# A change to a kernel

A Trainium2 kernel in Tile for eight cores. Each change is traced through the code before it is run; then its result is given, and at the end why.

## The inputs

From the reference program:

~~~python
D_MODEL = 1024
BATCH = 1
SEQ = 512
DEPTH = 2
CHUNK = 64
Q_BLOCK = 128
MEM_LEN = 256
BRANCH_D = D_MODEL // 2
N_BRANCH = 3
CONV_D = BRANCH_D
CONV_K = 31
DIFF_HEADS = 4
DIFF_DH = D_MODEL // 16
DIFF_VD = 2 * DIFF_DH
DIFF_D = DIFF_HEADS * DIFF_VD
GMLP_D = BRANCH_D
GMLP_GROUPS = 4
GMLP_GD = GMLP_D // GMLP_GROUPS
GMLP_CHUNK = 128
N_REL_BUCKETS = 32
REL_MAX_DIST = 128
XATTN_HEADS = 4
XATTN_DH = D_MODEL // 8
XATTN_D = XATTN_HEADS * XATTN_DH
D_FF = 2816
FFN_K = 3
EPS = 1e-6
NEG_INF = -1e30
COL_A = 2 * CONV_D
COL_QK = DIFF_HEADS * 2 * DIFF_DH
COL_V = DIFF_D
COL_C = 2 * GMLP_D
COL_G = N_BRANCH * D_MODEL
IN_COLS = COL_A + 2 * COL_QK + COL_V + COL_C + COL_G
SPLITS = (COL_A, COL_A + COL_QK, COL_A + 2 * COL_QK, COL_A + 2 * COL_QK + COL_V, COL_A + 2 * COL_QK + COL_V + COL_C)
kernel_name = 'hybrid_chunk_causal_encoder'
~~~

The reference program's inputs, by name, type and shape, before any split over the cores:

~~~text
x: bfloat16 [1, 512, 1024]
mem: bfloat16 [1, 256, 1024]
rel_bias: bfloat16 [32, 4]
norm_mix_g: bfloat16 [2, 1024]
w_in: bfloat16 [2, 1024, 6656]
gate_b: bfloat16 [2, 3, 1024]
conv_w: bfloat16 [2, 31, 512]
conv_b: bfloat16 [2, 512]
conv_ln_g: bfloat16 [2, 512]
conv_ln_b: bfloat16 [2, 512]
lam_q1: bfloat16 [2, 64]
lam_k1: bfloat16 [2, 64]
lam_q2: bfloat16 [2, 64]
lam_k2: bfloat16 [2, 64]
subln_g: bfloat16 [2, 128]
gmlp_ln_g: bfloat16 [2, 512]
gmlp_ln_b: bfloat16 [2, 512]
w_s: bfloat16 [2, 4, 128, 128]
b_s: bfloat16 [2, 4, 128]
w_br: bfloat16 [2, 3, 512, 1024]
w_out: bfloat16 [2, 1024, 1024]
norm_xattn_g: bfloat16 [2, 1024]
norm_mem_g: bfloat16 [2, 1024]
w_xq: bfloat16 [2, 1024, 512]
w_xkv: bfloat16 [2, 1024, 1024]
w_xo: bfloat16 [2, 512, 1024]
norm_ffn_g: bfloat16 [2, 1024]
w_up: bfloat16 [2, 1024, 5632]
ffn_conv_w: bfloat16 [2, 3, 5632]
ffn_conv_b: bfloat16 [2, 5632]
w_down: bfloat16 [2, 2816, 1024]
norm_final_g: bfloat16 [1024]
~~~

## The kernel

This version passes the check below. Parts that the changes do not touch are left out, as marked.

~~~python
import math
from contextlib import ExitStack
import numpy as np
import ml_dtypes
from concourse import mybir
import concourse.bass as bass
BF = mybir.dt.bfloat16
F32 = mybir.dt.float32
FH = mybir.dt.float16
AF = mybir.ActivationFunctionType
ALU = mybir.AluOpType
AX = mybir.AxisListType
G = [list(range(8))]
DEPTH = 2
EPS = 1e-6
# ... lines 16 to 31 left out
def kernel(tc, ins, outs):
    nc = tc.nc
    bf = ml_dtypes.bfloat16
    pid = nc.partition_id()
# ... lines 36 to 42 left out
    oh_d = nc.inline_tensor(oh[0:32].astype(bf), name="c_b")
# ... lines 44 to 47 left out
    cm_d = nc.inline_tensor(cm.astype(bf), name="c_dyn")
    wvec_d = nc.dram_tensor("wvec_scratch", [1, 640], BF)
# ... lines 50 to 66 left out
    ):
# ... lines 68 to 70 left out
        def tr_tile(shape=(128, 512), dt=FH):
            return pt.tile(list(shape), dt, name="tr")
        def bcast_load(eng, tile_ap, src_ap, n):
            eng.dma_start(out=tile_ap, in_=src_ap.unsqueeze(0).to_broadcast([n] + list(src_ap.shape)))
        xb = cp.tile([128, 512], BF, name="xb")
        nc.sync.dma_start(out=xb[0:64, :], in_=ins["x"][0][:, 0:512])
        nc.sync.dma_start(out=xb[64:128, :], in_=ins["x"][0][:, 512:1024])
        mhalf = cp.tile([128, 4], F32, name="mhalf")
        nc.gpsimd.memset(mhalf[:], -0.5)
        warm = cp.tile([128, 1], F32, name="warm")
        nc.scalar.activation(out=warm[:], in_=mhalf[:, 0:1], func=AF.Exp)
        cA = cp.tile([128, 448], BF, name="cA")
        nc.sync.dma_start(out=cA[:], in_=cA_d[:, :])
        ident, flip, id2 = cA[:, 0:128], cA[:, 128:256], cA[:, 256:320]
        def gb_load(src, nm, eng):
            t = cp.tile([128, 2, 512], BF, name=nm)
# ... lines 87 to 93 stand in the diff
        def load_win_a(l):
            w = ins["w_in"][l]
            wqk = wp.tile([128, 8, 128], BF, name="wqk")
            ld.dma_start(out=wqk[:, :, 0:64], in_=kview(w[:, bass.ds(1024 + pid * 64, 64)]))
            ld.dma_start(out=wqk[:, :, 64:128], in_=kview(w[:, bass.ds(1536 + pid * 64, 64)]))
            W["wqk"] = wqk
        def load_wv(l):
            w = ins["w_in"][l]
            wa = wp.tile([128, 8, 128], BF, name="wa")
            ld.dma_start(out=wa[:, :, 0:64], in_=kview(w[:, bass.ds(pid * 64, 64)]))
            ld.dma_start(out=wa[:, :, 64:128], in_=kview(w[:, bass.ds(512 + pid * 64, 64)]))
            W["wa"] = wa
            wv = wp.tile([128, 8, 128], BF, name="wv")
            ld.dma_start(out=wv[:], in_=kview(w[:, bass.ds(2048 + (pid // 2) * 128, 128)]))
            W["wv"] = wv
        def load_wg(l, which=(2, 0, 1)):
            w = ins["w_in"][l]
            if which[0] == 2:
                wg_ = wp.tile([128, 3, 8, 128], BF, name="wg")
                W["wg"] = wg_
            for i in which:
                ld.dma_start(out=W["wg"][:, i, :, :], in_=kview(w[:, bass.ds(3584 + 1024 * i + pid * 128, 128)]))
        def load_wc(l, which=(0, 1, 2, 3)):
            w = ins["w_in"][l]
            if which[0] == 0:
                wc_ = wp.tile([128, 8, 1024], BF, name="wc", tag="wc")
                W["wc"] = wc_
            for q in which:
                ld.dma_start(out=W["wc"][:, 2 * q:2 * q + 2, :], in_=kview(w[256 * q:256 * q + 256, 2560:3584]))
        def load_br(l, which=(2, 0, 1)):
            if which[0] == 2:
                wbr_ = wp.tile([128, 3, 4, 1024], BF, name="wbr", tag="wbr")
                W["br"] = wbr_
            wbr = W["br"]
            for i in which:
                for q in range(2):
                    ld.dma_start(out=wbr[:, i, 2 * q:2 * q + 2, :], in_=kview(ins["w_br"][l, i][256 * q:256 * q + 256, :]))
        def load_out(l):
            wout = wp.tile([128, 8, 1024], BF, name="wout")
            for q in range(4):
                ld.dma_start(out=wout[:, 2 * q:2 * q + 2, :], in_=kview(ins["w_out"][l][256 * q:256 * q + 256, :]))
            W["out"] = wout
        def load_x(l):
            wxx = wp.tile([128, 8192], BF, name="wxx", tag="wc")
            wxq = wxx[:, 0:4096].rearrange("p (k f) -> p k f", k=8)
            wxo = wxx[:, 4096:8192].rearrange("p (k f) -> p k f", k=4)
            for q in range(2):
                ld.dma_start(out=wxq[:, 4 * q:4 * q + 4, :], in_=kview(ins["w_xq"][l][512 * q:512 * q + 512, :]))
            for q in range(2):
                ld.dma_start(out=wxo[:, 2 * q:2 * q + 2, :], in_=kview(ins["w_xo"][l][256 * q:256 * q + 256, :]))
            W["x"] = (wxq, wxo)
        def load_ffn(l):
            wff = wp.tile([128, 8704], BF, name="wff", tag="wbr")
            wup = wff[:, 0:5632].rearrange("p (k f) -> p k f", k=8)
            wdn = wff[:, 5632:8704].rearrange("p (k f) -> p k f", k=3)
            for gq in range(2):
                for q in range(2):
                    ld.dma_start(out=wup[:, 4 * q:4 * q + 4, 352 * gq:352 * gq + 352],
                                 in_=kview(ins["w_up"][l][512 * q:512 * q + 512, bass.ds(2816 * gq + pid * 352, 352)]))
            ld.dma_start(out=wdn[:, 0:2, :], in_=kview(ins["w_down"][l][0:256, :]))
            ld.dma_start(out=wdn[:96, 2, :], in_=ins["w_down"][l][256:352, :])
            W["ffn"] = (wup, wdn)
# ... lines 156 to 180 stand in the diff
        nc.vector.tensor_scalar(out=id2h[:], in0=id2, scalar1=0.5, scalar2=None, op0=ALU.mult)
        glu = ap_.tile([128, 544], FH, name="glu")
        nc.gpsimd.memset(glu[:], 0.0)
        ones = cp.tile([1, 128], BF, name="ones")
        nc.gpsimd.memset(ones[:], 1.0)
        def rstd_of(src, p, n, scale, eps):
            v = tp.tile([128, 4], F32, name="rv")
            nc.vector.tensor_scalar(out=v[:p, :n], in0=src, scalar1=scale, scalar2=eps, op0=ALU.mult, op1=ALU.add)
            r = tp.tile([128, 4], F32, name="rr")
            nc.gpsimd.tensor_tensor(out=r[:p, :n], in0=v[:p, :n], in1=mhalf[:p, :n], op=ALU.pow)
            return r
        X = ap_.tile([128, 512], F32, name="X")
        nc.vector.tensor_copy(out=X[:], in_=xb[:])
        HV = (slice(0, 256), slice(256, 512))
        def add_X(ps, c):
            for q in HV:
                nc.vector.scalar_tensor_tensor(out=X[:, q], in0=ps[:, q], scalar=c, in1=X[:, q], op0=ALU.mult, op1=ALU.add)
# ... lines 198 to 218 left out
                trf = pt.tile([128, 256], F32, name="tr")
# ... lines 220 to 227 left out
        def keep_warm(rhs, n):
            ps = po.tile([128, 512], F32, name="warm_ps", tag="o_ps")
            for _ in range(n):
                nc.tensor.matmul(ps[:], lhsT=identh[:], rhs=rhs, start=True, stop=True)
        def norm_T(gt, nm):
            ss = square_sum()
            h = gained(gt)
            trf, r = transp_and_rstd(h, ss)
            rb = mm_tile()
            nc.tensor.matmul(rb[:, 0:64], lhsT=r[:, 0:1].to_broadcast([128, 128]), rhs=id2h[:], start=True, stop=True)
            rbs = tp.tile([128, 64], F32, name="rbs")
            nc.scalar.copy(out=rbs[:], in_=rb[:, 0:64])
            hs = ap_.tile([128, 512], FH, name=nm)
            for q in range(2):
                nc.vector.tensor_tensor(out=hs[:, 256 * q:256 * q + 256].rearrange("p (m t) -> p m t", m=4),
                                        in0=trf[q][:].rearrange("p (m t) -> p m t", m=4),
                                        in1=rbs[:].unsqueeze(1).to_broadcast([128, 4, 64]), op=ALU.mult)
            return hs
        def kt_of(m):
            return 4 * (m % 2) + m // 2
        def allgather(dst, src, pat="R p f -> S p R f"):
            with tc.collective(replica_groups=G, shared_outs=[dst], sems=1) as cc:
                inc = cc.remote_dma_broadcast_einops(dst, src, remote_sem=cc.sems[0], repeat=pat)
                cc.wait_inc(cc.sems[0], inc, acquire=[dst])
        def allgather_T(dst, src):
            sv = src[:].rearrange("p (m f) -> p m f", m=8)
            with tc.collective(replica_groups=G, shared_outs=[dst[:]], sems=2) as cc:
                incs = [cc.remote_dma_broadcast_einops(dst[:, 4 * q:4 * q + 4, :], sv[:, 4 * q:4 * q + 4, :], remote_sem=cc.sems[q],
                                                       repeat="R p m f -> S p m (R f)") for q in range(2)]
                for q in range(2):
                    cc.wait_inc(cc.sems[q], incs[q], acquire=[dst[:, 4 * q:4 * q + 4, :]])
        def alltoall(dst, src, pat="R p S f -> S p R f"):
# ... lines 260 to 304 stand in the diff
        nc.tensor.matmul(wv_ps[0:1, :], lhsT=tab[:, 0:1], rhs=onehot[:, 0:512], start=True, stop=True)
        nc.tensor.matmul(wv_ps2[0:1, 0:128], lhsT=tab[:, 0:1], rhs=onehot[:, 512:640], start=True, stop=True)
# ... lines 307 to 343 stand in the diff
                nc.vector.tensor_scalar(out=tok[:, 128 * a:128 * a + 128], in0=pkv[:, 128 * a:128 * a + 128], scalar1=mr[:, a:a + 1], scalar2=None, op0=ALU.mult)
            return tok
        def mem_kv_fin(l, tok):
            trk = pt.tile([128, 256], F32, name="tr")
            for a in range(2):
                nc.tensor.transpose(trk[:, 128 * a:128 * a + 128], tok[:, 128 * a:128 * a + 128], identf[:])
            nc.vector.tensor_scalar(out=tok[:], in0=tok[:], scalar1=selt[:, 1:2], scalar2=None, op0=ALU.mult)
            tk2 = tp.tile([128, 256], F32, name="tk2", tag="thT", bufs=1)
# ... lines 352 to 375 stand in the diff
            for l in range(DEPTH):
                tr = tr_tile(dt=BF)
                for g in range(4):
                    nc.tensor.transpose(tr[:, 64 * g:64 * g + 64], wsl[:, 4 * l + g, :], ident[0:64, 0:64])
                t = cp.tile([128, 4, 64], BF, name=f"wsT{l}")
                nc.vector.tensor_tensor(out=t[:], in0=tr[:, 0:256].rearrange("p (g t) -> p g t", g=4),
                                        in1=dynt[:, 0:64].unsqueeze(1).to_broadcast([128, 4, 64]), op=ALU.mult)
                wsT.append(t)
        def setup_lam():
            subg = cp.tile([128, 2], F32, name="subg")
            tr = tr_tile(dt=BF)
            nc.tensor.transpose(tr[:, 0:2], sgr[:], ident[0:2, 0:2])
            neglam = cp.tile([64, 2], F32, name="neglam")
            lp = ap_.tile([64, 4, 64], F32, name="lp", tag="xPT")
            nc.vector.tensor_tensor(out=lp[:].rearrange("p (a b) c -> p a b c", a=2), in0=lamt[:, 0:2, :, :], in1=lamt[:, 2:4, :, :], op=ALU.mult)
            ls = cp.tile([64, 4], F32, name="ls")
# ... lines 392 to 400 left out
        def load_fc():
            fcr = ap_.tile([4, 2, 2, 352], BF, name="fcr", tag="dR")
            for gq in range(2):
                nc.sync.dma_start(out=fcr[0:3, :, gq, :], in_=ins["ffn_conv_w"][:, :, bass.ds(2816 * gq + pid * 352, 352)].rearrange("l t c -> t l c"))
                nc.sync.dma_start(out=fcr[3:4, :, gq, :], in_=ins["ffn_conv_b"][:, bass.ds(2816 * gq + pid * 352, 352)].unsqueeze(0))
            return fcr
        def setup_fc(fcr):
            fc = cp.tile([128, 6, 8], F32, name="fc")
            tr = tr_tile(dt=BF)
# ... lines 410 to 432 left out
        for l in range(DEPTH):
# ... lines 434 to 443 left out
            def u_part():
                u_ps = mm_tile((128, 512))
                for g in range(4):
                    for m in range(8):
                        nc.tensor.matmul(u_ps[:, 64 * g:64 * g + 64], lhsT=wc[:, kt_of(m), 128 * g:128 * g + 128], rhs=hs[:, 64 * m:64 * m + 64],
                                         start=(m == 0), stop=(m == 7))
                u2 = ap_.tile([128, 256], F32, name="u2")
                gelu2(u_ps[:, 0:256], u2[:], (128, 256))
                return u2
            def v_mm():
                v_ps = mm_tile()
                for m in range(8):
                    nc.tensor.matmul(v_ps[:], lhsT=hT[:, m, bass.ds((pid // 2) * 128, 128)], rhs=wc[:, kt_of(m), 512:1024], start=(m == 0), stop=(m == 7))
                return v_ps
            def v_gelu(v_ps):
                v2 = tp.tile([128, 512], F32, name="v2", bufs=1)
                gelu2(v_ps[:], v2[:], (128, 512))
                return v2
            def v_norm(v2):
# ... lines 463 to 466 left out
                r = rstd_of(mv[:, 1:2], 128, 1, 1.0, 4 * EPS)
                vh = tp.tile([128, 512], F32, name="vh", bufs=1)
                nc.vector.scalar_tensor_tensor(out=vh[:], in0=v2[:], scalar=mv[:, 0:1], in1=P_glg[:, l, :], op0=ALU.subtract, op1=ALU.mult)
                vn = tp.tile([128, 512], FH, name="vn", bufs=1)
                nc.vector.scalar_tensor_tensor(out=vn[:], in0=vh[:], scalar=r[:, 0:1], in1=P_glb[:, l, :], op0=ALU.mult, op1=ALU.add)
                return vn
            if l > 0:
                u2 = u_part()
                keep_warm(hs[:], 3)
            ps = mm_tile()
            for m in range(8):
                nc.tensor.matmul(ps[:], lhsT=wqk[:, kt_of(m), :], rhs=hT[:, m, :], start=(m == 0), stop=(m == 7))
            qT = ap_.tile([64, 512], FH, name="qT")
            kT = ap_.tile([64, 512], FH, name="kT")
            nc.scalar.activation(out=qT[:], in_=ps[0:64, :], func=AF.Identity, scale=0.125)
            nc.vector.tensor_copy(out=kT[:], in_=ps[64:128, :])
# ... lines 483 to 488 stand in the diff
            prs, spss = {}, {}
            def score(i):
                n = 128 * (i + 1)
                s_ps = mm_tile()
                nc.tensor.matmul(s_ps[:, 0:n], lhsT=flip, rhs=Bt[:, 384 - 128 * i:512], start=True, stop=False)
                nc.tensor.matmul(s_ps[:, 0:n], lhsT=qT[:, 128 * i:128 * i + 128], rhs=kT[:, 0:n], start=False, stop=True)
                spss[i] = s_ps
            def soft(i):
                n = 128 * (i + 1)
                s_ps = spss[i]
                nm = tp.tile([128, 1], F32, name="nmax")
                nc.vector.tensor_reduce(out=nm[:], in_=s_ps[:, 0:n], axis=AX.X, op=ALU.max, negate=True)
                pr = tp.tile([128, n], FH, name=f"prob{i}", bufs=1)
                nc.scalar.activation(out=pr[:], in_=s_ps[:, 0:n], func=AF.Exp, bias=nm[:], accum_out=sm[:, i:i + 1])
                prs[i] = pr
            def glu_part():
                nc.vector.scalar_tensor_tensor(out=glu[0:64, 30:542], in0=tb[:], scalar=1.0, in1=ps[0:64, :], op0=ALU.add, op1=ALU.mult)
                nc.vector.tensor_copy(out=glu[64:128, 29:541], in_=glu[0:64, 30:542])
            score(3)
            soft(3)
# ... lines 509 to 524 stand in the diff
                    nc.tensor.matmul(psv[:, 128 * t:128 * t + 128], lhsT=hT[:, m, 128 * t:128 * t + 128], rhs=wv[:, kt_of(m), :],
                                     start=(m == 0), stop=(m == 7))
            V = ap_.tile([128, 4, 128], FH, name="V")
            nc.scalar.copy(out=V[:].rearrange("p a b -> p (a b)"), in_=psv[:])
            PTs = {}
            def ptr(i):
                n = 128 * (i + 1)
                tr = tr_tile()
                for j in range(i + 1):
                    nc.tensor.transpose(tr[:, 128 * j:128 * j + 128], prs[i][:, 128 * j:128 * j + 128], identh[:])
                PTi = ap_.tile([128, i + 1, 128], FH, name=f"PT{i}")
                nc.vector.tensor_copy(out=PTi[:, 0:i + 1, :].rearrange("p a b -> p (a b)"), in_=tr[:, 0:n])
                PTs[i] = PTi
            c_ps = mm_tile()
            def conv(b):
                nc.tensor.matmul(c_ps[:, 64 * b:64 * b + 64], lhsT=ones[:], rhs=cbt[:, l, :], start=True, stop=False)
# ... lines 541 to 554 left out
            o_s = ap_.tile([64, 4, 2, 128], F32, name="o_s", tag="xPT32")
            for hh in range(2):
                nc.vector.tensor_tensor(out=o_s[:, :, hh, :], in0=o_ps[64 * hh:64 * hh + 64, :, :],
                                        in1=ri[64 * hh:64 * hh + 64, :].unsqueeze(2).to_broadcast([64, 4, 128]), op=ALU.mult)
            exch(1, oR[:], o_s[:].rearrange("p i h v -> p (i h) v"))
            conv(3)
            c_s = ap_.tile([64, 4, 2, 64], FH, name="c_s")
            for hh in range(2):
# ... lines 563 to 592 stand in the diff
                ps = mm_tile()
                for m in range(8):
                    nc.tensor.matmul(ps[:], lhsT=wg[:, i, kt_of(m), :], rhs=hT[:, m, :], start=(m == 0), stop=(m == 7))
                nc.scalar.activation(out=gs[:, i, :, :].rearrange("p s t -> p (s t)"), in_=ps[:], func=AF.Tanh, scale=0.5,
                                     bias=gbias[:, 3 * l + i:3 * l + i + 1])
                exch(2 + i, gR[:, i, :, :], gs[:, i, :, :])
            def sv_part():
                sv_ps = mm_tile()
                for g in range(4):
                    nc.tensor.matmul(sv_ps[:, 64 * g:64 * g + 64], lhsT=ones[:], rhs=bsl[:, 4 * l + g, :], start=True, stop=False)
                    nc.tensor.matmul(sv_ps[:, 64 * g:64 * g + 64], lhsT=vn[:, 128 * g:128 * g + 128], rhs=wsT[l][:, g, :], start=False, stop=True)
                ycT = ap_.tile([128, 4, 64], FH, name="ycT")
                nc.vector.tensor_tensor(out=ycT[:].rearrange("p a b -> p (a b)"), in0=sv_ps[:, 0:256], in1=u2[:], op=ALU.mult)
# ... lines 606 to 612 left out
            ojk = tp.tile([64, 128], FH, name="ojk", bufs=1)
            for k in range(4):
                nc.scalar.activation(out=ojk[:], in_=od[:, k, :], func=AF.Square, accum_out=oss[:, k:k + 1])
# ... lines 616 to 622 left out
            rc = rstd_of(mv[:, 1:2], 64, 1, 1.0, EPS)
            ro = rstd_of(oss[:], 64, 4, 1.0 / 128, EPS)
            za = tp.tile([64, 512], F32, name="za", bufs=1)
            nc.vector.tensor_scalar(out=za[:], in0=cRf, scalar1=mv[:, 0:1], scalar2=rc[:64, 0:1], op0=ALU.subtract, op1=ALU.mult)
            rdg = tp.tile([64, 4, 64], F32, name="rdg", bufs=1)
# ... lines 628 to 633 stand in the diff
                for f in range(8):
                    for k in range(4):
                        nc.tensor.matmul(b_ps[:, 64 * f:64 * f + 64], lhsT=wbr[:, i, k, 128 * f:128 * f + 128], rhs=yT[:, k, :],
                                         start=(k == 0), stop=(k == 3))
                return b_ps
            def gmul(out, i, b_ps, q):
                nc.vector.scalar_tensor_tensor(out=out[:, q], in0=gR[:, i, :, :].rearrange("p r t -> p (r t)")[:, q], scalar=1.0,
                                               in1=b_ps[:, q], op0=ALU.add, op1=ALU.mult)
            ALL = slice(0, 512)
            bC = br(2, ycT)
            trz = pt.tile([128, 256], F32, name="tr")
            for k in range(4):
                nc.tensor.transpose(trz[:, 64 * k:64 * k + 64], za[:, 128 * k:128 * k + 128], identf[0:64, 0:64])
            zT = tp.tile([128, 4, 64], F32, name="zT", bufs=1)
            thT = tp.tile([128, 4, 64], F32, name="thT", bufs=1)
# ... lines 649 to 652 left out
            tr = pt.tile([128, 256], F32, name="tr")
# ... lines 654 to 661 left out
            mC = tp.tile([128, 512], F32, name="mC", bufs=1)
            gmul(mC, 2, bC, ALL)
            bB = br(1, ybT)
            mB = tp.tile([128, 512], F32, name="mB", bufs=1, tag="v2")
            gmul(mB, 1, bB, ALL)
            nc.vector.tensor_tensor(out=mC[:], in0=mC[:], in1=mB[:], op=ALU.add)
            bA = br(0, yaT)
            mA = tp.tile([128, 512], F32, name="mA", bufs=1, tag="vh")
            mT = ap_.tile([128, 8, 64], FH, name="mT")
            mTf = mT[:].rearrange("p a b -> p (a b)")
            for q in HV:
                gmul(mA, 0, bA, q)
                nc.vector.tensor_tensor(out=mTf[:, q], in0=mA[:, q], in1=mC[:, q], op=ALU.add)
            w_ps = mm_tile()
            for f in range(8):
                for h in range(2):
                    nc.tensor.matmul(w_ps[64 * h:64 * h + 64, :], lhsT=mT[:, f, :], rhs=wout[:, f, 512 * h:512 * h + 512],
# ... lines 679 to 685 stand in the diff
            keep_warm(mTf, 3)
            add_X(w_ps, 0.25)
            dbg(f"xmix{l}", X[:])
            load_ffn(l)
            if l == 0:
                load_win_a(1)
                load_wv(1)
                load_wg(1)
            wxq, wxo = W["x"]
            h2f = gained(G_x[:, l, :])
            ss = square_sum()
            trf, r = transp_and_rstd(h2f, ss)
            h2 = ap_.tile([128, 2, 512], FH, name="h2")
            for i, q in enumerate(HV):
                nc.scalar.copy(out=h2[:, 0, q], in_=trf[i][:])
                nc.vector.tensor_tensor(out=h2[:, 1, q], in0=trf[i][:], in1=h2[:, 0, q], op=ALU.subtract)
# ... lines 702 to 704 left out
            for g in range(4):
                for hl in range(2):
                    for m in range(8):
                        nc.tensor.matmul(q_ps[:, 64 * g:64 * g + 64], lhsT=wxq[:, kt_of(m), 128 * g:128 * g + 128], rhs=h2[:, hl, 64 * m:64 * m + 64],
                                         start=(m + hl == 0), stop=(m + hl == 8))
            xq = ap_.tile([128, 2, 4, 64], FH, name="xq")
            xqh = xq[:, 0].rearrange("p a b -> p (a b)")
            nc.scalar.copy(out=xqh, in_=q_ps[:, 0:256])
            nc.vector.tensor_tensor(out=xq[:, 1].rearrange("p a b -> p (a b)"), in0=q_ps[:, 0:256], in1=xqh, op=ALU.subtract)
            nm = tp.tile([128, 2], F32, name="xnm")
            xp = tp.tile([128, 2, 256], FH, name="xp", bufs=1)
            sm = tp.tile([128, 2], F32, name="xsm")
            ri = tp.tile([128, 2], F32, name="xri")
            tr = tr_tile()
            xPT = ap_.tile([128, 4, 128], FH, name="xPT")
            s_pss = []
            for j in range(2):
                s_ps = mm_tile()
                s_pss.append(s_ps)
# ... lines 724 to 730 stand in the diff
            keep_warm(xq[:].rearrange("p a b c -> p (a b c)"), 4)
            for j in range(2):
                nc.vector.reciprocal(out=ri[:, j:j + 1], in_=sm[:, j:j + 1])
                nc.vector.tensor_scalar(out=xp[:, j, :], in0=xp[:, j, :], scalar1=ri[:, j:j + 1], scalar2=None, op0=ALU.mult)
                for mt in range(2):
                    o = (2 * j + mt) * 128
                    nc.tensor.transpose(tr[:, o:o + 128], xp[:, j, 128 * mt:128 * mt + 128], identh[:])
                if j == 0:
                    nc.vector.tensor_copy(out=xPT[:, 0:2, :].rearrange("p a b -> p (a b)"), in_=tr[:, 0:256])
                else:
                    nc.scalar.copy(out=xPT[:, 2:4, :].rearrange("p a b -> p (a b)"), in_=tr[:, 256:512])
            xo_ps = mm_tile()
            xoT = ap_.tile([128, 4, 64], FH, name="xoT")
# ... lines 744 to 750 stand in the diff
            for k in range(4):
                for h in range(2):
                    nc.tensor.matmul(ps[64 * h:64 * h + 64, :], lhsT=xoT[:, k, :], rhs=wxo[:, k, 512 * h:512 * h + 512], start=(k == 0), stop=(k == 3))
            add_X(ps, 1.0)
            dbg(f"xatt{l}", X[:])
            h3 = norm_T(G_f[:, l, :], "hs3")
            keep_warm(h3[:], 6)
            hF = ap_.tile([128, 8, 512], FH, name="hT2", tag="hT")
            allgather_T(hF, h3)
            if l == 0:
                fc = setup_fc(fcr)
                hold(hF[0:1, 7, 0:8])
                load_out(1)
                load_wc(1)
            wup, wdn = W["ffn"]
            acts = []
            def conv_taps(ps, y, f, t0, t1, base):
# ... lines 768 to 770 left out
                for d in (1, 2):
                    lo = max(t0, d)
# ... lines 773 to 802 left out
            ds_ = ap_.tile([128, 8, 512], FH, name="ds_", tag="hT")
            dR = ap_.tile([128, 8, 512], FH, name="dR")
            for S0 in (0, 4):
                pss = {}
                for js in ((0, 1), (2,)):
                    for S in range(S0, S0 + 4):
# ... lines 809 to 817 left out
                        if js[0] == 2:
                            if S % 2 == 0:
                                nc.vector.tensor_copy(out=ds_[:, S, :], in_=ps[:])
                            else:
                                nc.scalar.copy(out=ds_[:, S, :], in_=ps[:])
            with tc.collective(replica_groups=G, shared_outs=[dR[:]], sems=2) as cd:
                incs = [cd.remote_dma_broadcast_einops(dR[:, :, q], ds_[:, :, q], remote_sem=cd.sems[i], rearrange="R p S f -> S p R f")
# ... lines 825 to 831 stand in the diff
            for q in HV:
                ps = mm_tile()
                for R in range(8):
                    nc.tensor.matmul(ps[:, 0:256], lhsT=identh[:], rhs=dR[:, R, q], start=(R == 0), stop=(R == 7))
                nc.vector.scalar_tensor_tensor(out=X[:, q], in0=ps[:, 0:256], scalar=0.5, in1=X[:, q], op0=ALU.mult, op1=ALU.add)
            dbg(f"xffn{l}", X[:])
            if l + 1 < DEPTH:
                hs = norm_T(G_mix[:, l + 1, :], "hs1")
                hT = ap_.tile([128, 8, 512], FH, name="hT1", tag="hT")
                allgather_T(hT, hs)
                hold(hT[0:1, 7, 0:8])
                load_br(1, (0, 1))
        ss = square_sum()
        ps_r = sumsq_rows(ss)
        r = rstd_of(ps_r[:, 0:1], 128, 1, 1.0 / 1024, EPS)
        hfin = tp.tile([128, 512], BF, name="hfin", bufs=1)
# ... lines 848 to 853 left out
~~~

## The check

Each version is built for the chip and then run in the instruction-level simulator with its race detector on. The run must end, and the outputs must be finite and agree with the reference within bounds. A version can fail by a data race, a semaphore race, a deadlock, NaN or inf, wrong values, a read of memory that it has not written, or a refusal by the build. The simulator fills memory that was never written with NaN and refuses most reads of bytes that still belong to an earlier tile. Tile gives a tile its slot at its first write; tiles of one tag take their slots in the order in which the code first writes them, while other ready work may be reordered; a deadlock over slots is found when the kernel is built.

## Change 1, to the kernel above

~~~diff
--- before.py
+++ after.py
@@ -87,7 +87,11 @@
             for h in range(2):
                 bcast_load(eng, t[64 * h:64 * h + 64, :, :], src[:, 512 * h:512 * h + 512], 64)
             return t
-        G_mix = gb_load(ins["norm_mix_g"], "G_mix", nc.sync)
+        G_mix = gb_load(ins["norm_mix_g"], "G_mix", nc.scalar)
+        tab = cp.tile([32, 1], BF, name="tab")
+        nc.scalar.dma_start(out=tab[:], in_=ins["rel_bias"][:, :])
+        onehot = ap_.tile([32, 640], BF, name="onehot", tag="gs")
+        nc.scalar.dma_start(out=onehot[:], in_=oh_d[:, :])
         W = {}
         def kview(ap):
             return ap.rearrange("(k p) f -> p k f", p=128)
@@ -156,25 +160,10 @@
         scr = cp.tile([1, 8], FH, name="scr")
         def hold(ap):
             nc.sync.dma_start(out=scr[:], in_=ap)
-        tab = cp.tile([32, 1], BF, name="tab")
-        nc.sync.dma_start(out=tab[:], in_=ins["rel_bias"][:, :])
-        onehot = ap_.tile([32, 640], BF, name="onehot", tag="gs")
-        nc.sync.dma_start(out=onehot[:], in_=oh_d[:, :])
-        mgr = cp.tile([128, 2, 8], BF, name="mgr")
-        nc.sync.dma_start(out=mgr[:], in_=ins["norm_mem_g"][:, :].rearrange("l (p k) -> p l k", k=8))
-        mkv = wp.tile([128, 10240], BF, name="mkv", tag="wbr")
-        memr = mkv[:, 0:2048].rearrange("p (a f) -> p a f", a=2)
-        wkv = mkv[:, 2048:4096].rearrange("p (l k f) -> p l k f", l=2, k=8)
-        memT = mkv[:, 4096:6144].rearrange("p (k t) -> p k t", k=8)
-        gWhi = mkv[:, 6144:8192].rearrange("p (l k f) -> p l k f", l=2, k=8)
-        gWlo = mkv[:, 8192:10240].rearrange("p (l k f) -> p l k f", l=2, k=8)
-        nc.sync.dma_start(out=memr, in_=ins["mem"][0].rearrange("(a p) f -> p a f", p=128))
-        for l in range(DEPTH):
-            nc.sync.dma_start(out=wkv[:, l, :, :], in_=ins["w_xkv"][l].rearrange("(p k) f -> p k f", k=8))
-        load_win_a(0)
         identh = cp.tile([128, 128], FH, name="identh")
         identf = cp.tile([128, 128], F32, name="identf")
         nc.vector.tensor_copy(out=identf[:], in_=ident)
+        nc.vector.tensor_copy(out=identh[:], in_=ident)
         cmbt = cp.tile([128, 128], F32, name="cmbt")
         nc.vector.tensor_copy(out=cmbt[:], in_=cA[:, 320:448])
         id2h = cp.tile([128, 64], F32, name="id2h")
@@ -260,45 +249,8 @@
             with tc.collective(replica_groups=G, shared_outs=[dst], sems=1) as cc:
                 inc = cc.remote_dma_broadcast_einops(dst, src, remote_sem=cc.sems[0], rearrange=pat)
                 cc.wait_inc(cc.sems[0], inc, acquire=[dst])
-        hs = norm_T(G_mix[:, 0, :], "hs1")
-        hT = ap_.tile([128, 8, 512], FH, name="hT1", tag="hT")
-        hold(hs[0:1, 0:8])
-        allgather_T(hT, hs)
+        load_win_a(0)
         load_wv(0)
-        dynt = cp.tile([128, 66], BF, name="dynt")
-        nc.sync.dma_start(out=dynt[:], in_=cm_d[bass.ds(pid, 1)].rearrange("o p c -> (o p) c"))
-        wl = cp.tile([32, 128], BF, name="wl")
-        nc.gpsimd.memset(wl[:], 0.0)
-        for l in range(DEPTH):
-            nc.sync.dma_start(out=wl[16 * l:16 * l + 15, :], in_=ins["conv_w"][l][0:30, :].rearrange("(a b) c -> a (b c)", b=2))
-            nc.sync.dma_start(out=wl[16 * l + 15:16 * l + 16, 0:64], in_=ins["conv_w"][l][30:31, :])
-        load_wg(0, (2,))
-        cbt = cp.tile([1, 2, 64], BF, name="cbt")
-        nc.sync.dma_start(out=cbt[:], in_=ins["conv_b"][:, :].unsqueeze(0))
-        gbr = cp.tile([6, 128], BF, name="gbr")
-        nc.sync.dma_start(out=gbr[:], in_=ins["gate_b"][:, :, bass.ds(pid * 128, 128)].rearrange("l a b -> (l a) b"))
-        load_wg(0, (0,))
-        wsl = ap_.tile([64, 8, 128], BF, name="wsl", tag="h2")
-        nc.sync.dma_start(out=wsl[:], in_=ins["w_s"][:, :, bass.ds((pid % 2) * 64, 64), :].rearrange("l g t s -> t (l g) s"))
-        bsl = cp.tile([1, 8, 64], BF, name="bsl")
-        nc.sync.dma_start(out=bsl[:], in_=ins["b_s"][:, :, bass.ds((pid % 2) * 64, 64)].rearrange("l g t -> (l g) t").unsqueeze(0))
-        load_wg(0, (1,))
-        def row_load(nm, p):
-            t = cp.tile([p, 2, 512], BF, name=nm + "_t")
-            bcast_load(nc.sync, t[:], ins[nm][:, :], p)
-            return t
-        P_glg, P_glb = row_load("gmlp_ln_g", 128), row_load("gmlp_ln_b", 128)
-        load_wc(0, (0, 1))
-        clr = cp.tile([16, 128], BF, name="clr")
-        nc.sync.dma_start(out=clr[0:8, :], in_=ins["conv_ln_g"][:, :].rearrange("l (k p) -> (l k) p", p=128))
-        nc.sync.dma_start(out=clr[8:16, :], in_=ins["conv_ln_b"][:, :].rearrange("l (k p) -> (l k) p", p=128))
-        lamt = ap_.tile([64, 4, 2, 64], BF, name="lamt", tag="hs3")
-        for i, nm in enumerate(("lam_q1", "lam_q2", "lam_k1", "lam_k2")):
-            bcast_load(nc.sync, lamt[:, i, :, :], ins[nm][:, :], 64)
-        sgr = cp.tile([2, 128], BF, name="sgr")
-        nc.sync.dma_start(out=sgr[:], in_=ins["subln_g"][:, :])
-        load_wc(0, (2, 3))
-        nc.vector.tensor_copy(out=identh[:], in_=ident)
         Bt = cp.tile([128, 512], BF, name="Bt")
         wv_ps = mm_tile()
         wv_ps2 = mm_tile()
@@ -307,37 +259,90 @@
         wvec = ap_.tile([1, 640], BF, name="wvec", tag="act2")
         nc.vector.tensor_copy(out=wvec[:, 0:512], in_=wv_ps[0:1, :])
         nc.vector.tensor_copy(out=wvec[:, 512:640], in_=wv_ps2[0:1, 0:128])
+        nc.sync.dma_start(out=wvec_d[:, :], in_=wvec[:])
+        hs = norm_T(G_mix[:, 0, :], "hs1")
+        nc.sync.dma_start(out=Bt[:], in_=bass.AP(wvec_d, 0, [[1, 128], [1, 512]]))
+        hT = ap_.tile([128, 8, 512], FH, name="hT1", tag="hT")
+        hold(hs[0:1, 0:8])
+        keep_warm(hs[:], 6)
+        allgather_T(hT, hs)
+        dynt = cp.tile([128, 66], BF, name="dynt")
+        nc.sync.dma_start(out=dynt[:], in_=cm_d[bass.ds(pid, 1)].rearrange("o p c -> (o p) c"))
+        wl = cp.tile([32, 128], BF, name="wl")
+        nc.gpsimd.memset(wl[:], 0.0)
+        for l in range(DEPTH):
+            nc.sync.dma_start(out=wl[16 * l:16 * l + 15, :], in_=ins["conv_w"][l][0:30, :].rearrange("(a b) c -> a (b c)", b=2))
+            nc.sync.dma_start(out=wl[16 * l + 15:16 * l + 16, 0:64], in_=ins["conv_w"][l][30:31, :])
+        nc.gpsimd.memset(Bt[64:128, 448:512], -1e30)
+        cbt = cp.tile([1, 2, 64], BF, name="cbt")
+        nc.sync.dma_start(out=cbt[:], in_=ins["conv_b"][:, :].unsqueeze(0))
+        gbr = cp.tile([6, 128], BF, name="gbr")
+        nc.sync.dma_start(out=gbr[:], in_=ins["gate_b"][:, :, bass.ds(pid * 128, 128)].rearrange("l a b -> (l a) b"))
+        load_wc(0)
+        def row_load(nm, p):
+            t = cp.tile([p, 2, 512], BF, name=nm + "_t")
+            bcast_load(nc.sync, t[:], ins[nm][:, :], p)
+            return t
+        P_glg, P_glb = row_load("gmlp_ln_g", 128), row_load("gmlp_ln_b", 128)
+        load_wg(0, (2,))
+        wsl = ap_.tile([64, 8, 128], BF, name="wsl", tag="h2")
+        nc.sync.dma_start(out=wsl[:], in_=ins["w_s"][:, :, bass.ds((pid % 2) * 64, 64), :].rearrange("l g t s -> t (l g) s"))
+        bsl = cp.tile([1, 8, 64], BF, name="bsl")
+        nc.sync.dma_start(out=bsl[:], in_=ins["b_s"][:, :, bass.ds((pid % 2) * 64, 64)].rearrange("l g t -> (l g) t").unsqueeze(0))
+        lamt = ap_.tile([64, 4, 2, 64], BF, name="lamt", tag="hs3")
+        for i, nm in enumerate(("lam_q1", "lam_q2", "lam_k1", "lam_k2")):
+            bcast_load(nc.sync, lamt[:, i, :, :], ins[nm][:, :], 64)
+        sgr = cp.tile([2, 128], BF, name="sgr")
+        nc.sync.dma_start(out=sgr[:], in_=ins["subln_g"][:, :])
+        load_wg(0, (0, 1))
+        clr = cp.tile([16, 128], BF, name="clr")
+        nc.sync.dma_start(out=clr[0:8, :], in_=ins["conv_ln_g"][:, :].rearrange("l (k p) -> (l k) p", p=128))
+        nc.sync.dma_start(out=clr[8:16, :], in_=ins["conv_ln_b"][:, :].rearrange("l (k p) -> (l k) p", p=128))
+        M = {}
+        def load_mem():
+            M["mgr"] = cp.tile([128, 2, 8], BF, name="mgr")
+            nc.sync.dma_start(out=M["mgr"][:], in_=ins["norm_mem_g"][:, :].rearrange("l (p k) -> p l k", k=8))
+            memr_ = ap_.tile([128, 2, 1024], BF, name="memr", tag="dR")
+            M["memr"] = memr_[:]
+            m0 = ap_.tile([128, 4096], BF, name="mem0", tag="kvR0")
+            m1 = ap_.tile([128, 4096], BF, name="mem1", tag="kvR1")
+            M["wkv"] = m0[:, 0:2048].rearrange("p (l k f) -> p l k f", l=2, k=8)
+            M["T"] = m1[:, 0:2048].rearrange("p (k t) -> p k t", k=8)
+            M["hi"] = [m[:, 2048:3072].rearrange("p (k f) -> p k f", k=8) for m in (m0, m1)]
+            M["lo"] = [m[:, 3072:4096].rearrange("p (k f) -> p k f", k=8) for m in (m0, m1)]
+            nc.sync.dma_start(out=M["memr"], in_=ins["mem"][0].rearrange("(a p) f -> p a f", p=128))
+            for l in range(DEPTH):
+                nc.sync.dma_start(out=M["wkv"][:, l, :, :], in_=ins["w_xkv"][l].rearrange("(p k) f -> p k f", k=8))
         mg = cp.tile([128, 16], F32, name="mg")
-        nc.vector.tensor_copy(out=mg[:], in_=mgr[:].rearrange("p l k -> p (l k)"))
-        mss = tp.tile([128, 2], F32, name="mss")
-        mjunk = tp.tile([128, 1024], BF, name="mjunk", bufs=1, tag="v2")
-        for a in range(2):
-            nc.scalar.activation(out=mjunk[:], in_=memr[:, a, :], func=AF.Square, accum_out=mss[:, a:a + 1])
         mr = cp.tile([128, 2], F32, name="mr")
-        mrr = rstd_of(mss[:], 128, 2, 1.0 / 1024, EPS)
-        nc.vector.tensor_copy(out=mr[:], in_=mrr[:, 0:2])
-        for q in range(2):
-            tr = pt.tile([128, 1024], BF, name="tr")
-            for i in range(4):
-                for a in range(2):
-                    nc.tensor.transpose(tr[:, 256 * i + 128 * a:256 * i + 128 * a + 128], memr[:, a, 4 * q + i::8], ident)
-            nc.vector.tensor_copy(out=memT[:, 4 * q:4 * q + 4, :].rearrange("p k t -> p (k t)"), in_=tr[:])
-        nc.gpsimd.dma_start(out=wvec_d[:, :], in_=wvec[:])
-        nc.gpsimd.dma_start(out=Bt[:], in_=bass.AP(wvec_d, 0, [[1, 128], [1, 512]]))
-        nc.gpsimd.memset(Bt[64:128, 448:512], -1e30)
+        def mem_T():
+            memr = M["memr"]
+            nc.vector.tensor_copy(out=mg[:], in_=M["mgr"][:].rearrange("p l k -> p (l k)"))
+            mss = tp.tile([128, 2], F32, name="mss")
+            mjunk = tp.tile([128, 1024], BF, name="mjunk", bufs=1, tag="mC")
+            for a in range(2):
+                nc.scalar.activation(out=mjunk[:], in_=memr[:, a, :], func=AF.Square, accum_out=mss[:, a:a + 1])
+            mrr = rstd_of(mss[:], 128, 2, 1.0 / 1024, EPS)
+            for q in range(2):
+                tr = pt.tile([128, 1024], BF, name="tr")
+                for i in range(4):
+                    for a in range(2):
+                        nc.tensor.transpose(tr[:, 256 * i + 128 * a:256 * i + 128 * a + 128], memr[:, a, 4 * q + i::8], ident)
+                nc.vector.tensor_copy(out=M["T"][:, 4 * q:4 * q + 4, :].rearrange("p k t -> p (k t)"), in_=tr[:])
+            nc.vector.tensor_copy(out=mr[:], in_=mrr[:, 0:2])
         kvs = ap_.tile([128, 2, 512], FH, name="kvs")
         selt = cp.tile([128, 2], F32, name="selt")
         def mem_w(l):
             for k in range(8):
-                nc.scalar.activation(out=gWhi[:, l, k, :], in_=wkv[:, l, k, :], func=AF.Copy, scale=mg[:, 8 * l + k:8 * l + k + 1])
-                nc.vector.scalar_tensor_tensor(out=gWlo[:, l, k, :], in0=wkv[:, l, k, :], scalar=mg[:, 8 * l + k:8 * l + k + 1],
-                                               in1=gWhi[:, l, k, :], op0=ALU.mult, op1=ALU.subtract)
+                nc.scalar.activation(out=M["hi"][l][:, k, :], in_=M["wkv"][:, l, k, :], func=AF.Copy, scale=mg[:, 8 * l + k:8 * l + k + 1])
+                nc.vector.scalar_tensor_tensor(out=M["lo"][l][:, k, :], in0=M["wkv"][:, l, k, :], scalar=mg[:, 8 * l + k:8 * l + k + 1],
+                                               in1=M["hi"][l][:, k, :], op0=ALU.mult, op1=ALU.subtract)
         def mem_kv_mm(l):
             pkv = mm_tile()
             for a in range(2):
-                for hl, gw in enumerate((gWhi, gWlo)):
+                for hl, gw in enumerate((M["hi"][l], M["lo"][l])):
                     for k in range(8):
-                        nc.tensor.matmul(pkv[:, 128 * a:128 * a + 128], lhsT=memT[:, k, 128 * a:128 * a + 128], rhs=gw[:, l, k, :],
+                        nc.tensor.matmul(pkv[:, 128 * a:128 * a + 128], lhsT=M["T"][:, k, 128 * a:128 * a + 128], rhs=gw[:, k, :],
                                          start=(hl + k == 0), stop=(hl + k == 8))
             tok = tp.tile([128, 256], F32, name="tok", tag="zT", bufs=1)
             for a in range(2):
@@ -352,24 +357,22 @@
             nc.vector.scalar_tensor_tensor(out=tk2[:], in0=trk[:], scalar=selt[:, 0:1], in1=tok[:], op0=ALU.mult, op1=ALU.add)
             nc.vector.tensor_copy(out=kvs[:, l, 0:256], in_=tk2[:])
             nc.vector.tensor_tensor(out=kvs[:, l, 256:512], in0=tk2[:], in1=kvs[:, l, 0:256], op=ALU.subtract)
-        mem_w(0)
-        tok0 = mem_kv_mm(0)
-        tr = tr_tile(dt=BF)
-        nc.tensor.transpose(tr[:, 0:32], wl[:], ident[0:32, 0:32])
         wcol = cp.tile([128, 32], BF, name="wcol")
-        nc.vector.tensor_scalar(out=wcol[:], in0=tr[:, 0:32], scalar1=0.5, scalar2=None, op0=ALU.mult)
+        def setup_wcol():
+            tr = tr_tile(dt=BF)
+            nc.tensor.transpose(tr[:, 0:32], wl[:], ident[0:32, 0:32])
+            nc.vector.tensor_scalar(out=wcol[:], in0=tr[:, 0:32], scalar1=0.5, scalar2=None, op0=ALU.mult)
         diag = []
         def make_diag(l):
             d = cp.tile([128, 16, 64], BF, name=f"diag{l}")
             nc.gpsimd.tensor_tensor(out=d[:], in0=id2.unsqueeze(1).to_broadcast([128, 16, 64]),
                                     in1=wcol[:, 16 * l:16 * l + 16].unsqueeze(2).to_broadcast([128, 16, 64]), op=ALU.mult)
             diag.append(d)
-        make_diag(0)
         gbias = cp.tile([128, 6], F32, name="gbias")
-        tr = tr_tile(dt=BF)
-        nc.tensor.transpose(tr[:, 0:6], gbr[:], ident[0:6, 0:6])
-        nc.vector.tensor_scalar(out=gbias[:], in0=tr[:, 0:6], scalar1=0.5, scalar2=None, op0=ALU.mult)
-        kvR = ap_.tile([128, 2, 8, 512], FH, name="kvR")
+        def setup_gbias():
+            tr = tr_tile(dt=BF)
+            nc.tensor.transpose(tr[:, 0:6], gbr[:], ident[0:6, 0:6])
+            nc.vector.tensor_scalar(out=gbias[:], in0=tr[:, 0:6], scalar1=0.5, scalar2=None, op0=ALU.mult)
         wsT, fc, subg, neglam = [], None, None, None
         g_x = [None] * DEPTH
         def setup_ws():
@@ -483,6 +486,10 @@
             ps = mm_tile()
             for m in range(8):
                 nc.tensor.matmul(ps[:], lhsT=wa[:, kt_of(m), :], rhs=hT[:, m, :], start=(m == 0), stop=(m == 7))
+            if l == 0:
+                setup_wcol()
+                make_diag(0)
+                setup_gbias()
             tb = tp.tile([64, 512], F32, name="tb", bufs=1)
             nc.scalar.activation(out=tb[:], in_=ps[64:128, :], func=AF.Tanh, scale=0.5)
             sm = tp.tile([128, 4], F32, name="psum_")
@@ -509,16 +516,14 @@
             glu_part()
             score(2)
             soft(2)
-            if l > 0:
-                v_ps = v_mm()
+            v_ps = v_mm()
             score(1)
             soft(1)
             score(0)
             soft(0)
             ri = tp.tile([128, 4], F32, name="rinv")
             nc.vector.reciprocal(out=ri[:], in_=sm[:])
-            if l > 0:
-                v2 = v_gelu(v_ps)
+            v2 = v_gelu(v_ps)
             psv = mm_tile()
             for t in range(4):
                 for m in range(8):
@@ -563,30 +568,17 @@
                 nc.scalar.copy(out=c_s[:, :, hh, :], in_=c_ps[64 * hh:64 * hh + 64, 0:256].rearrange("p (b c) -> p b c", b=4))
             exch(0, cR[:], c_s[:].rearrange("p b h c -> p (b h) c"))
             if l == 0:
+                hold(c_s[0:1, 0, 0, 0:8])
+                load_mem()
+                load_br(0, (2,))
+                u2 = u_part()
                 nc.vector.tensor_copy(out=selt[:], in_=dynt[:, 64:66])
-                mem_kv_fin(0, tok0)
-                mem_w(1)
-                tok1 = mem_kv_mm(1)
                 setup_ws()
                 subg, neglam = setup_lam()
-                mem_kv_fin(1, tok1)
                 clc = cp.tile([128, 16], F32, name="clc")
                 tr = tr_tile(dt=BF)
                 nc.tensor.transpose(tr[:, 0:16], clr[:], ident[0:16, 0:16])
                 nc.vector.tensor_copy(out=clc[:], in_=tr[:, 0:16])
-                G_x = gb_load(ins["norm_xattn_g"], "G_x", nc.sync)
-                G_f = gb_load(ins["norm_ffn_g"], "G_f", nc.sync)
-                fcr = load_fc()
-                g_fin = cp.tile([128, 512], BF, name="g_fin")
-                for h in range(2):
-                    bcast_load(nc.sync, g_fin[64 * h:64 * h + 64, :], ins["norm_final_g"][512 * h:512 * h + 512], 64)
-                load_br(0)
-                load_out(0)
-                make_diag(1)
-                u2 = u_part()
-                v_ps = v_mm()
-                v2 = v_gelu(v_ps)
-                load_x(0)
             vn = v_norm(v2)
             gs = ap_.tile([128, 3, 8, 64], FH, name="gs")
             def gate(i):
@@ -628,6 +620,25 @@
             nc.vector.tensor_tensor(out=rdg[:], in0=identf[0:64, 0:64].unsqueeze(1).to_broadcast([64, 4, 64]),
                                     in1=ro[:64, 0:4].unsqueeze(2).to_broadcast([64, 4, 64]), op=ALU.mult)
             gate(1)
+            if l == 0:
+                hold(gs[0:1, 0, 0, 0:8])
+                load_br(0, (1,))
+                hold(gs[0:1, 1, 0, 0:8])
+                load_br(0, (0,))
+                load_out(0)
+                G_x = gb_load(ins["norm_xattn_g"], "G_x", nc.sync)
+                load_x(0)
+                mem_T()
+                mem_w(0)
+                tok = mem_kv_mm(0)
+                make_diag(1)
+                mem_w(1)
+                mem_kv_fin(0, tok)
+                fcr = load_fc()
+                G_f = gb_load(ins["norm_ffn_g"], "G_f", nc.sync)
+                g_fin = cp.tile([128, 512], BF, name="g_fin")
+                for h in range(2):
+                    bcast_load(nc.sync, g_fin[64 * h:64 * h + 64, :], ins["norm_final_g"][512 * h:512 * h + 512], 64)
             wbr, wout = W["br"], W["out"]
             def br(i, yT):
                 b_ps = mm_tile()
@@ -679,7 +690,8 @@
                                      start=(f == 0), stop=(f == 7))
             wcol_stack.close()
             dbg(f"gate{l}", gR[:].rearrange("p a r t -> p (a r) t"))
-            allgather(kvR[:, l, :, :], kvs[:, l, :])
+            kvR = ap_.tile([128, 8, 512], FH, name=f"kvR{l}")
+            allgather(kvR[:], kvs[:, l, :])
             if l > 0:
                 hold(gR[0:1, 1, 0, 0:8])
                 load_x(l)
@@ -724,7 +736,7 @@
                 for t, (a, b) in enumerate(((0, 0), (0, 1), (1, 0))):
                     for hh in range(2):
                         nc.tensor.matmul(s_ps[64 * hh:64 * hh + 64, 0:256], lhsT=xq[:, a, 2 * j + hh, :],
-                                         rhs=kvR[:, l, 2 * j + hh, 256 * b:256 * b + 256], start=(t == 0), stop=(t == 2))
+                                         rhs=kvR[:, 2 * j + hh, 256 * b:256 * b + 256], start=(t == 0), stop=(t == 2))
                 nc.vector.tensor_reduce(out=nm[:, j:j + 1], in_=s_ps[:, 0:256], axis=AX.X, op=ALU.max, negate=True)
                 nc.vector.tensor_scalar(out=nm[:, j:j + 1], in0=nm[:, j:j + 1], scalar1=rs[:], scalar2=None, op0=ALU.mult)
                 nc.scalar.activation(out=xp[:, j, :], in_=s_ps[:, 0:256], func=AF.Exp, scale=rs[:], bias=nm[:, j:j + 1], accum_out=sm[:, j:j + 1])
@@ -744,7 +756,7 @@
             for hd in range(4):
                 j, hh = hd // 2, hd % 2
                 for mt in range(2):
-                    nc.tensor.matmul(xo_ps[:, 64 * hd:64 * hd + 64], lhsT=kvR[:, l, 4 + hd, 128 * mt:128 * mt + 128],
+                    nc.tensor.matmul(xo_ps[:, 64 * hd:64 * hd + 64], lhsT=kvR[:, 4 + hd, 128 * mt:128 * mt + 128],
                                      rhs=xPT[:, 2 * j + mt, 64 * hh:64 * hh + 64], start=(mt == 0), stop=(mt == 1))
             nc.scalar.copy(out=xoT[:].rearrange("p a b -> p (a b)"), in_=xo_ps[:, 0:256])
             ps = mm_tile()
@@ -825,7 +837,11 @@
                         for i, q in enumerate(HV)]
                 for i, q in enumerate(HV):
                     cd.wait_inc(cd.sems[i], incs[i], acquire=[dR[:, :, q]])
-            keep_warm(ds_[:, 7, :], 10)
+            if l == 0:
+                tok = mem_kv_mm(1)
+                mem_kv_fin(1, tok)
+            else:
+                keep_warm(ds_[:, 7, :], 10)
             if l == 0:
                 hold(dR[0:1, 7, 0:8])
                 load_br(1, (2,))
~~~

### Trace

1. Hunks in order.
   - G_mix moves to the scalar queue, and `tab`/`onehot` (tag "gs") load there early.
   - The mkv tile (tag "wbr") and its loads go. The `identh` copy moves up.
   - The first `norm_T`/`allgather_T` moves below the bias matmuls. Weight and row loads are reordered, and `load_win_a(0)` moves down.
   - The `wvec_d` round trip goes from gpsimd to sync.
   - `load_mem` puts memr on tag "dR", mem0 on "kvR0" and mem1 on "kvR1". `mem_T` replaces inline code, with mjunk on tag "mC".
   - wcol and gbias become functions, called in layer 0 after the `wa` matmuls.
   - v_mm/v_gelu are unconditional.
   - The layer-0 block after `exch(0, ...)` is thinned, and a new block follows `gate(1)`.
   - kvR becomes one [128, 8, 512] tile per layer, and `mem_kv_mm(1)` runs beside the FFN exchange.

2. Early names. `onehot` and `tab` are each written by one DMA on nc.scalar, and the matmuls `lhsT=tab[:, 0:1], rhs=onehot[:, 0:512]` and `512:640` read exactly 640 columns. Scalar is a legal HWDGE queue with no cast. gs takes the "gs" slot long after those matmuls. `identh` is now written right after `identf`, before `keep_warm(hs[:], 6)` reads it as lhsT. Both matmul operands are FH. Its output lands in `po` tag "o_ps", and nothing reads it.

3. The DRAM round trip. Could `Bt` load before `wvec_d` is stored? The store is `nc.sync.dma_start(out=wvec_d[:, :], ...)`; the load is `in_=bass.AP(wvec_d, 0, [[1, 128], [1, 512]])`, last element 127 + 511 = 638, inside 640. The Trainium skill says (DMA) that two DMAs on one queue are not ordered in their data, so queue order does not close it. Both accesses name the same tensor handle `wvec_d`, which Tile's read-after-write tracking over access patterns can see, whichever engine issues them. That gives a semaphore wait. The replaced pair on gpsimd had the same need, since the same queue ordered its data no better. Then `nc.gpsimd.memset(Bt[64:128, 448:512], -1e30)` is a write after the DMA's write to a tracked tile, now across queues, and gets its wait. `score` reads Bt later. What remains is only how far DRAM tracking reaches.

4. First gather. hs is produced, held, kept warm and gathered into hT. `load_win_a(0)` now precedes its reader in `wqk[:, kt_of(m), :]`, and `load_wv(0)` follows. `load_wc(0)` uses default (0,1,2,3), so `which[0] == 0` creates the tile and four DMAs fill k 0..7. `load_wg(0, (2,))` creates, and `(0, 1)` reuses `W["wg"]`. All three gates are filled.

5. memr on "dR". Writers in order for that slot: memr (4096 B), fcr, dR (8192 B). memr is read by the Square activations and by `memr[:, a, 4 * q + i::8]` in `mem_T`; i=0,q=0 starts at column 0, i=3,q=1 at 7, 128 elements each, the last at 7+127*8=1023. `load_fc()` comes after `mem_T()`, so fcr's first write waits for those reads. fcr is read in `setup_fc(fcr)`, before dR is written. No reader follows its successor.

6. mem0 and mem1. Each is 4096 × 2 = 8192 B, and kvR{l} is 8 × 512 × 2 = 8192 B: the two tiles replace 16384 B in total. Views: wkv 0:2048 = 2·8·128, T 0:2048 = 8·256, hi 2048:3072, lo 3072:4096, all disjoint. Could the layer-0 gather write over wkv[1] before it is used? Readers of mem0: `mem_w(0)`, `mem_kv_mm(0)`, and `mem_w(1)` (wkv[1], into m1's hi/lo). All stand after `gate(1)`, before `allgather(kvR[:], kvs[:, 0, :])`. Peers write remotely, but kvR sits in `shared_outs`, so the collective's ready signals follow the local slot release. mem1 is last read by `mem_kv_mm(1)` in layer 0's FFN, and kvR1 is written first in layer 1.

7. Is anything in the memory path read before its write? `mg` and `mr` are written in `mem_T()`, ahead of `mem_w(0)` (mg) and `mem_kv_mm(0)` (mr). selt is copied from dynt in the earlier layer-0 block, ahead of `mem_kv_fin(0, tok)`. kvs[:,0] is written before layer 0's gather. kvs[:,1] is written beside the FFN exchange, before layer 1's. mrr (tag "rr") is copied to mr with no other `rstd_of` between; rc and ro are consumed by za and rdg before `gate(1)`.

8. Scratch tags. tok (tag "zT") and tk2 ("thT") are 1024 B, like zT and thT. In layer 0 tok is written and consumed by `mem_kv_fin(0, tok)` before zT's tile. The second tok comes after the branch code, and layer 1's zT after that. mjunk is 1024 × 2 = 2048 B, equal to mC, and dead before mC. No tile must outlive the next holder of its slot.

9. PSUM. `mem_T`'s tr is [128, 1024] BF, 2048 B, one bank, evacuated per q. pkv is read by the two tensor_scalars. v_ps in layer 0 is now held across score(1)/score(0) in the order layer 1 already uses. `u_part()` follows the c_s copies that release c_ps. Beside the FFN, each pss tile is copied into ds_ first. The mm pool's depth is left out, but this adds no longer nesting.

10. wcol, gbias, diag. `setup_wcol()`, `make_diag(0)` and `setup_gbias()` run in layer 0 before conv and before the gates. `make_diag(1)` appends second, so diag[1] is layer 1's. `wsT` and `subg, neglam` keep their place before their use.

11. Does a hold block its own producer on the sync queue? `hold(c_s[0:1, 0, 0, 0:8])` follows the c_s copies, whose inputs were loaded earlier. `hold(gs[0:1, 1, 0, 0:8])` follows `gate(1)`. gate(0) is called in lines left out; the order (2, 0, 1) of weight loads fits an earlier call, but it is not shown. After the holds, `load_br(0, (1,))` and `(0,)` reuse the tile made by `load_br(0, (2,))`. All precede `wbr, wout = W["br"], W["out"]`. `load_x(0)` waits for the wc tile's readers, `u_part` and `v_mm`, which need nothing from behind the hold. `load_fc` waits on `mem_T`, whose loads stand earlier. No cycle appears.

12. Weighing. No certain fault was traced. The riskiest new access is peers' writes into the kvR0 slot that held mem0, closed by `shared_outs=[dst]` with every mem0 reader printed earlier. Next is the `wvec_d` round trip on sync, closed by dependency on the shared handle. Space does not grow. The forecast is a pass, with residual doubt about a race on `wvec_d` and about unprinted pool depths.

Verdict before the run: it passes the check (chance of passing: 77 in 100).

### Result

The version passed the check.

## Why change 1 passed

A near version read memory that it had not written, or went out of bounds:

~~~text
concourse.bass_interp.WorkerFailure: Worker process crashed during simulation: 1 (exit code 1), 2 (exit code 1), 3 (exit code 1), 4 (exit code 1), 5 (exit code 1), 7 (exit code 1), 8 (exit code 1)
Worker 1 raised RuntimeError: Attempt to read data for sbuf tensor mg_257 (id: 48) accessed memory that's uninitialized
(The other workers' errors are in this exception's `raised`, and on stderr.)
~~~

From that version to this one:

~~~diff
--- before.py
+++ after.py
@@ -629,6 +629,6 @@
                 G_x = gb_load(ins["norm_xattn_g"], "G_x", nc.sync)
                 load_x(0)
+                mem_T()
                 mem_w(0)
-                mem_T()
                 tok = mem_kv_mm(0)
                 make_diag(1)
~~~

The easiest place to break was the order of the three calls in the new layer-0 block. The change moves the fill of `mg` from inline code into `mem_T()`: `nc.vector.tensor_copy(out=mg[:], in_=M["mgr"][:]...)`. Its only printed readers are the two ops of `mem_w`, through `scale=mg[:, 8 * l + k:8 * l + k + 1]` and `scalar=mg[...]`. Allocating `mg` outside both functions writes nothing.

Here `mem_T()` stands before `mem_w(0)`, so each read of `mg` follows the copy as a tracked read-after-write. The same call also writes `mr` and `M["T"]` before `mem_kv_mm(0)` reads them, and `mem_w(1)` follows it too.

The near version calls `mem_w(0)` first. Its 8 activations then read columns 0 to 7 of `mg` with no earlier writer in the code, so there is no write for Tile to wait on. The message says this: `sbuf tensor mg_257` "accessed memory that's uninitialized". Which instruction read it is not printed; likely the first activation of `mem_w(0)`.

The deciding rule comes from the check's statement, a read of memory not written fails, and from the message. What a chip would do with the near order was not run.

The trace in hindsight. The forecast was right. Step 7 decided it: "`mg` and `mr` are written in `mem_T()`, ahead of `mem_w(0)` (mg) and `mem_kv_mm(0)` (mr)" is the order whose reversal fails. Step 12 ranked the `kvR0` slot as riskiest instead; that access was closed in step 6. Step 9 left the PSUM pool depth open, step 11 the place of gate(0), and step 11 also took the queue of `ld` for granted; those lines are left out. The pass settles, for this checker, the doubts about a race on `wvec_d` and about pool depths. It does not settle the race on `wvec_d` for the chip.

To carry over. When inline setup is moved into functions called later, list for each tile allocated outside them the function that writes it and the one that reads it, and check that the calls stand in that order.
